# Two-layer transformer trunk with memory attention and gated feed-forward blocks

A Trainium2 kernel in Tile, and a series of changes to it. Each change is traced through the code, then its result is given.

The kernel runs two layers, each with a token mixer, attention over a memory, an output projection and a gated feed-forward block. Weight units of 128 × 1024 arrive by DMA, mostly in `raw` tiles; Scalar and Vector split them, or sums of their blocks, into an F32R high part and a remainder, and TensorE forms most products as three matmuls accumulated in PSUM. The first feed-forward product works on 2 × 2 blocks with seven products per `Quad`: "1" and "2" form `c11`, and "6", "5", "7", "3" and "4" accumulate into `self.b` and `self.c`. Three early quads are prepared during `out_proj`, and the other nineteen run in a loop. Pools with a fixed number of slots per tag hold all tiles; the scheduler derives the semaphores from the tile accesses, and the token-mixing parts fix TensorE's order with `tc.manual_schedule`.

## The inputs

The reference program's inputs, by name, type and shape:

~~~text
x: float32 [1, 1024, 1024]
mem: float32 [1, 256, 1024]
mix_norm: float32 [2, 1024]
mem_norm: float32 [2, 1024]
w_mem_kv: float32 [2, 1024, 512]
w_out: float32 [2, 1024, 1024]
hg_w_in: float32 [1, 1024, 3328]
hg_lb: float32 [3, 768]
hg_onorm: float32 [1, 768]
gm_w_in: float32 [1, 1024, 1792]
gm_ln_g: float32 [1, 768]
gm_ln_b: float32 [1, 768]
gm_ws: float32 [1, 6, 128, 128]
gm_bs: float32 [1, 6, 128]
ffn_norm: float32 [2, 1024]
w_ffn_in: float32 [2, 1024, 5632]
w_ffn_out: float32 [2, 2816, 1024]
final_norm: float32 [1024]
~~~

## The kernel

This version passes the check below. Parts that the changes do not touch are left out, as marked.

~~~python
from contextlib import ExitStack
import numpy as np
import concourse.bass as bass
import concourse.tile as tile
from concourse import mybir
from concourse._compat import with_exitstack
F32 = mybir.dt.float32
F32R = mybir.dt.float32r
U8 = mybir.dt.uint8
AF = mybir.ActivationFunctionType
ALU = mybir.AluOpType
AX = mybir.AxisListType
P = 128
D = 1024
S = 1024
HALF = 512
KB = D // P
D_TOK = 768
D_MEM = 256
HEADS = 6
M = 256
F_BLOCKS = 22
D_FF = F_BLOCKS * P
EPS = 1e-6
LEVELS = 7
MASKED = 5
MAIN_AHEAD = 2
LN_EXP_SET = 6
MEM_TAGS = [
# ... lines 30 to 32 left out
BESIDE = [
# ... lines 34 to 40 left out
ATT_STEPS = {1: 3, 3: 3, 5: 2, 6: 2, 7: 2}
MIX_STEPS = 15
AHEAD_STEP = 9
C_MIX, C_MEMN, C_FFN, C_FIN, C_ON, C_LNG, C_LNB, C_LB = 0, 16, 32, 48, 56, 62, 68, 74
N_COLS = 92
U_KV = [0, 4]
U_V0 = 8
U_HEAD = 14
U_QM = [32, 40]
U_V1 = 34
U_U = 42
U_WO = [48, 56]
U_FI = [64, 130]
U_FO = [108, 174]
N_UNITS = 196
@with_exitstack
def trunk(ctx: ExitStack, tc: tile.TileContext, xT, memT, wu, cols, wT, bs, ident_in, out):
    nc = tc.nc
    const = ctx.enter_context(tc.tile_pool(name="const", bufs=1))
    xp = ctx.enter_context(tc.tile_pool(name="xp", bufs=16))
    hp = ctx.enter_context(tc.tile_pool(name="hp", bufs=32))
    wp = ctx.enter_context(tc.tile_pool(name="wp", bufs=1))
    nrm = ctx.enter_context(tc.tile_pool(name="nrm", bufs=14))
    ps_mm = ctx.enter_context(tc.tile_pool(name="ps_mm", bufs=4, space=bass.MemoryType.PSUM))
    ps_sm = ctx.enter_context(tc.tile_pool(name="ps_sm", bufs=4, space=bass.MemoryType.PSUM))
    dram = ctx.enter_context(tc.tile_pool(name="dram", bufs=1, space=bass.MemoryType.DRAM))
    def mm_ps():
        return ps_mm.tile([P, HALF], F32, name="mm", tag="mm")
    def sm_ps():
        return ps_sm.tile([P, HALF], F32, name="sm", tag="sm")
    cl = const.tile([P, N_COLS], F32, name="cl")
    nc.sync.dma_start(out=cl, in_=cols)
    ones_d = const.tile([P, P], F32, name="ones_d")
    nc.vector.memset(ones_d, 1.0 / D)
    ones_v = const.tile([P, P], F32, name="ones_v")
    nc.vector.memset(ones_v, 1.0 / P)
    eps = const.tile([P, 1], F32, name="eps")
    nc.vector.memset(eps, EPS)
    gn = const.tile([P, C_LNG], F32, name="gn")
    nc.vector.tensor_scalar(gn, cl[:, :C_LNG], -0.5, None, op0=ALU.mult)
    def gain(c):
        return gn[:, c : c + 1]
    order = []
    order += [U_QM[0], U_QM[0] + 1, U_V0, U_V0 + 1]
    order += [U_KV[0] + i for i in range(4)] + [U_KV[1] + i for i in range(4)]
    order += [U_HEAD, U_HEAD + 1]
    for h in range(HEADS):
        for kind, n in BESIDE[h]:
            order += {
                "head": [U_HEAD + 3 * n, U_HEAD + 3 * n + 1],
                "gate": [U_HEAD + 3 * n + 2],
                "values": [U_V0 + 2 * n, U_V0 + 2 * n + 1],
            }[kind]
    order += [U_WO[0] + i for i in range(8)]
    order += [None]
    order += [U_V1 + i for i in range(6)] + [U_QM[1], U_QM[1] + 1] + [U_U + i for i in range(6)]
    order += [U_WO[1] + i for i in range(8)]
    order += [None]
    ready = {}
    state = {"n": 0, "fetched": 0}
    raws, elsewhere = {}, {}
    def fetch_unit():
        u = order[state["fetched"]]
        state["fetched"] += 1
        raws[u] = raw_tile()
        nc.sync.dma_start(out=raws[u], in_=wu[u])
    def load_unit():
        u = order[state["n"]]
        state["n"] += 1
        if u not in raws:
            fetch_unit()
        raw = raws.pop(u)
        halves = [raw[:, i * HALF : (i + 1) * HALF] for i in range(2)]
        ready[u] = [elsewhere[u](x) if u in elsewhere else wsplit(x) for x in halves]
    def raw_tile():
        return wp.tile([P, 1024], F32, name="raw", tag="raw", bufs=3)
    def wsplit(src):
        hi = wp.tile([P, HALF], F32R, name="wh", tag="wh", bufs=9)
        nc.scalar.copy(hi, src)
        lo = wp.tile([P, HALF], F32R, name="wl", tag="wl", bufs=9)
        nc.vector.tensor_tensor(lo, src, hi.bitcast(F32), op=ALU.subtract)
        return hi, lo
    def wcut(w, at, n=P):
        return cut(w[at // HALF], slice(at % HALF, at % HALF + n))
    def unit(u):
        while u not in ready:
            load_unit()
        at = min(order.index(u) + MAIN_AHEAD, len(order) - 1)
        while state["n"] <= at and order[state["n"]] is not None:
            load_unit()
        return ready[u]
    def split(src, pool=hp, tag="h"):
        bufs = {"bufs": 24} if tag == "e" else {}
        hi = pool.tile([P, HALF], F32R, name="hi", tag=tag, **bufs)
        nc.scalar.copy(hi, src)
        lo = pool.tile([P, HALF], F32R, name="lo", tag=tag, **bufs)
        nc.vector.tensor_tensor(lo, src, hi.bitcast(F32), op=ALU.subtract)
        return hi, lo
    def mm3(ps, a, b, first, last):
        (ah, al), (bh, bl) = a, b
        nc.tensor.matmul(ps, ah, bh, start=first, stop=False)
        nc.tensor.matmul(ps, ah, bl, start=False, stop=False)
        nc.tensor.matmul(ps, al, bh, start=False, stop=last)
    def cut(pair, sl):
        return pair[0][:, sl], pair[1][:, sl]
    def fm_unit(u, acts, kbs=range(KB), bank=mm_ps):
        steps = fm_steps(u, acts, kbs, bank)
        ps = next(steps)
        for _ in steps:
            pass
        return ps
    def fm_steps(u, acts, kbs=range(KB), bank=mm_ps):
        w = unit(u)
        ps = bank()
        kbs = list(kbs)
        for i, kb in enumerate(kbs):
            mm3(ps, wcut(w, kb * P), acts[kb], i == 0, i == len(kbs) - 1)
            yield ps
    def ntile(name):
        return nrm.tile([P, HALF], F32, name=name, tag="n")
    def load_log_tables():
        nc.scalar.add_instruction(
            mybir.InstLoadActFuncSet(name=nc.get_next_instruction_name(), act_func_set_id=LN_EXP_SET, ins=[], outs=[])
        )
    class Sum:
        def __init__(self, adder=None, n=HALF, reload=True, pool=nrm, tag="n", bufs=None):
            self.acc, self.tails, self.adder, self.n, self.reload = None, [], adder or nc.gpsimd, n, reload
            self.count = 0
            self.at = (pool, {"tag": tag} if bufs is None else {"tag": tag, "bufs": bufs})
        def add(self, src, last=False):
            if self.acc is None:
                sq = nrm.tile([P, HALF], F32, name="acc", tag="n")[:, : self.n]
            else:
                sq = self.at[0].tile([P, HALF], F32, name="sq", **self.at[1])[:, : self.n]
# ... lines 175 to 183 left out
        def rstd(self):
            ps = sm_ps()[:, : self.n]
            parts = [self.acc] + self.tails
            for i, x in enumerate(parts):
                nc.tensor.matmul(ps, ones_d, x, start=i == 0, stop=i == len(parts) - 1)
            return rsqrt(ps, self.square, self.n)
# ... lines 190 to 200 left out
        def piece(self, sl):
            r = Sum(nc.vector, sl.stop - sl.start, self.reload)
            r.acc = self.acc[:, sl]
            return r
    def spread(r, nt):
        rb = nrm.tile([P, HALF], F32, name="rb", tag="n")[:, : nt * P]
        nc.vector.tensor_copy(rb.rearrange("p (t f) -> p t f", f=P), r.unsqueeze(2).broadcast_to([P, nt, P]))
        ps = sm_ps()[:, : nt * P]
        for t in range(nt):
            nc.tensor.transpose(ps[:, t * P : (t + 1) * P], rb[:, t * P : (t + 1) * P], ident)
        return ps
    def rsqrt(ps, after, n=HALF):
        r = nrm.tile([P, HALF], F32, name="r", tag="n")[:, :n]
        a = nrm.tile([P, HALF], F32, name="a", tag="n")[:, :n]
# ... lines 215 to 224 left out
    def normed(xt, r, col, kbs=range(KB)):
        return [pair for _, pair in normed_split([xt[kb] for kb in kbs], r, [col + kb for kb in kbs], lambda: ntile("hf"))]
    def normed_split(xs, r, cols, place, **where):
        res, before = [], None
        for x, c in zip(xs, cols):
            hf = place()
            nc.vector.scalar_tensor_tensor(hf, x, gain(c), r, op0=ALU.mult, op1=ALU.mult)
            if before is not None:
                res.append((before, split(before, **where)))
            before = hf
        return res + [(before, split(before, **where))]
    load_log_tables()
    xin = [[], []]
    def load_x(half, kb):
        t = xp.tile([P, HALF], F32, name="xin", tag="x")
        nc.sync.dma_start(out=t, in_=xT[kb, half])
        xin[half].append(t)
# ... lines 242 to 251 left out
    ident = const.tile([P, P], F32, name="ident")
# ... lines 253 to 258 left out
    def gained(half):
        acts[half] = []
        for kb in range(KB):
            x = xin[half][kb]
            hi = hp.tile([P, HALF], F32R, name="hi", tag="h")
            nc.scalar.activation(hi, x, AF.Copy, scale=gain(C_MIX + kb))
            lo = hp.tile([P, HALF], F32R, name="lo", tag="h")
# ... lines 266 to 268 left out
    def norms_in(half):
        rt = const.tile([P, 4], F32, name=f"rt{half}")
        nc.vector.tensor_copy(rt, sums[half].rstd_t())
        r = ntile("r")
        nc.scalar.copy(r, spread(rt, 4))
        return r, rt
    gained(0)
    def together(*chains):
        chains = list(chains)
        while chains:
            chains = [c for c in chains if next(c, chains) is not chains]
    kTs = [None, None]
    def attention(layer, pool, qm, b, half, into):
        both = [[], []]
        q, k = split(qm, nrm, "n"), kTs[layer]
        yield
        for tp in range(2):
            pss = [sm_ps() for _ in range(2)]
            for i in range(2):
                t = 2 * tp + i
                for n, (qx, kx) in enumerate(((0, 0), (0, 1), (1, 0))):
                    for j in range(2):
                        hd = slice(j * 64, j * 64 + 64)
                        nc.tensor.matmul(
                            pss[j][:, i * M : (i + 1) * M], q[qx][hd, t * P : (t + 1) * P],
                            k[kx][hd, b * M : (b + 1) * M], start=n == 0, stop=n == 2,
                        )
            yield
            for j, ps in enumerate(pss):
                st = pool.tile([P, 8], F32, name="st", tag="st", bufs=4)
                nc.vector.tensor_reduce(st[:, 0:2], ps.rearrange("p (i m) -> p i m", i=2), axis=AX.X, op=ALU.max)
                nc.vector.tensor_scalar(st[:, 2:4], st[:, 0:2], -0.125, None, op0=ALU.mult)
                pr = pool.tile([P, 2, M], F32, name="pr", tag="pr", bufs=4)
                for i in range(2):
                    nc.scalar.activation(
                        pr[:, i, :], ps[:, i * M : (i + 1) * M], AF.Exp, bias=st[:, 2 + i : 3 + i], scale=0.125,
                        accum_out=st[:, 4 + i : 5 + i],
                    )
                nc.vector.reciprocal(st[:, 6:8], st[:, 4:6])
                for i in range(2):
                    nc.vector.tensor_scalar(pr[:, i, :], pr[:, i, :], st[:, 6 + i : 7 + i], None, op0=ALU.mult)
                both[j].append(pr)
                yield
        turned = []
        for mb in range(2):
            for j in range(2):
                pt = sm_ps()
                for t in range(4):
                    nc.tensor.transpose(
                        pt[:, t * P : (t + 1) * P], both[j][t // 2][:, t % 2, mb * P : (mb + 1) * P], ident
                    )
                pts = ntile("pts") if mb else pool.tile([P, HALF], F32, name="pts", tag="pts", bufs=2)
                nc.scalar.copy(pts, pt)
                turned.append(pts)
                yield
        po = sm_ps()
        for mb in range(2):
            for j in range(2):
                nc.tensor.matmul(
                    po[j * 64 : j * 64 + 64, :], vm[layer][:, mb, b * P + j * 64 : b * P + j * 64 + 64], turned[2 * mb + j],
                    start=(mb == 0), stop=(mb == 1),
                )
        yield
        o = xp.tile([P, HALF], F32, name="mo", tag="x")
        nc.scalar.copy(o, po)
        into[half][6 + b] = o
    def out_proj(layer, ex, heads, x_old, k_order):
        hs = [[None] * KB, [None] * KB]
        for half in range(2):
            for kb in k_order:
                hs[half][kb] = split(heads[half][kb])
        xn = [[None] * KB, [None] * KB]
        sums = [Sum(), Sum()]
        LAG, EARLY = 5, 3
        for d in (2, 3):
            elsewhere[U_WO[layer] + d] = lambda x: split(x, ex, "e")
        seq = [(i, 0) for i in range(LAG)]
        for i in range(KB):
            seq.append((i, 1))
            if i + LAG < KB:
                seq.append((i + LAG, 0))
        a_last = seq.index((KB - 1, 0))
        EARLY_AT = a_last - 2
        for n, (d, half) in enumerate(seq):
            t = xp.tile([P, HALF], F32, name="xn", tag="x")
            tc.keep_in_program_order(nc.sync.dma_start(out=t, in_=x_old[d, half]))
            ps = fm_unit(U_WO[layer] + d, hs[half], k_order)
            nc.vector.tensor_tensor(t, ps, t, op=ALU.add)
            xn[half][d] = t
            sums[half].add(t)
            if n == EARLY_AT:
                quads = [Quad(layer, i, ex) for i in range(EARLY)]
                for name in "12":
                    for q in quads:
                        q.weights(name)
                for q in quads:
                    q.early_sums()
            if n == a_last:
                ra = sums[0].rstd()
        first = normed_split(
            xn[0], ra, [C_FFN + layer * KB + kb for kb in range(KB)],
            lambda: ex.tile([P, HALF], F32, name="hfa", tag="e", bufs=24),
        )
        return xn, first, sums[1], quads
    class Quad:
        def __init__(self, layer, n, early=None):
            u1 = U_FI[layer] + n // 2 * 4 + n % 2
            r1 = raw_tile()
            nc.sync.dma_start(out=r1, in_=wu[u1])
            self.early = early
            self.apart = "" if early is None else ("12", "12", "")[n]
            if early is not None:
                r2 = [early.tile([P, HALF], F32, name="r2", tag="e", bufs=24) for _ in range(2)]
                for i in range(2):
                    nc.sync.dma_start(out=r2[i], in_=wu[u1 + 2][:, i * HALF : (i + 1) * HALF])
                self.a = {"21": r2[0], "22": r2[1]}
            else:
                self.a = {}
            self.a["11"], self.a["12"] = r1[:, :HALF], r1[:, HALF:]
            self.u2, self.w = u1 + 2, {}
        def second(self):
            r2 = raw_tile()
            nc.sync.dma_start(out=r2, in_=wu[self.u2])
            self.a["21"], self.a["22"] = r2[:, :HALF], r2[:, HALF:]
        def early_sums(self):
            a = self.a
            self.weights("4")
            nc.vector.tensor_tensor(a["22"], a["21"], a["22"], op=ALU.add)
            nc.vector.tensor_tensor(a["21"], a["11"], a["21"], op=ALU.subtract)
            nc.vector.tensor_tensor(a["11"], a["22"], a["11"], op=ALU.subtract)
            nc.vector.tensor_tensor(a["12"], a["12"], a["11"], op=ALU.subtract)
            a["5"], a["7"], a["6"], a["3"] = a["22"], a["21"], a["11"], a["12"]
        def sums(self):
            a = self.a
            a["7"] = ntile("s3")
            nc.vector.tensor_tensor(a["7"], a["11"], a["21"], op=ALU.subtract)
            nc.vector.tensor_tensor(a["21"], a["21"], a["22"], op=ALU.add)
            nc.vector.tensor_tensor(a["11"], a["21"], a["11"], op=ALU.subtract)
            nc.vector.tensor_tensor(a["12"], a["12"], a["11"], op=ALU.subtract)
            a["5"], a["6"], a["3"] = a["21"], a["11"], a["12"]
        def weights(self, names):
            for name in names:
                src = self.a[{"1": "11", "2": "12", "4": "22"}.get(name, name)]
                self.w[name] = split(src, self.early, "e") if name in self.apart else wsplit(src)
        def product(self, name, ps, acts, start=False):
            for i in range(4):
                (ah, al), (bh, bl) = cut(self.w[name], slice(i * P, (i + 1) * P)), acts[i]
                for k, (a, b) in enumerate(((ah, bh), (ah, bl), (al, bh))):
                    nc.tensor.matmul(
                        ps, a, b, start=start and i == 0 and k == 0, stop=i == 3 and k == 2, skip_group_check=True
                    )
        def head(self, acts):
            self.head1(acts)
            self.head2(acts)
        def head1(self, acts):
            self.b = mm_ps()
            self.product("1", self.b, acts["1"], True)
            self.c11 = ntile("c11")
            nc.scalar.copy(self.c11, self.b)
        def head2(self, acts, bank=mm_ps):
            a = bank()
            self.product("2", a, acts["2"], True)
            nc.vector.tensor_tensor(self.c11, a, self.c11, op=ALU.add)
        def step(self, name, acts, early=False):
            if name == "3":
                if early:
                    self.c = sm_ps()
                self.product("3", self.c, acts, early)
                if early:
                    self.p = ntile("c22")
                    nc.scalar.copy(self.p, self.c)
                else:
                    nc.vector.tensor_tensor(self.u, self.c, self.u, op=ALU.add)
            elif name == "5":
                if not early:
                    self.c = sm_ps()
                self.product("5", self.c, acts, not early)
                if early:
                    nc.vector.tensor_tensor(self.p, self.c, self.p, op=ALU.subtract)
                else:
                    self.p = ntile("c22")
                    nc.scalar.copy(self.p, self.c)
            elif name == "6":
                self.product("6", self.b, acts)
                self.u = ntile("c12")
                if early:
                    nc.scalar.copy(self.u, self.b)
                    nc.vector.tensor_tensor(self.u, self.c, self.u, op=ALU.add)
                else:
                    nc.scalar.copy(self.u, self.b)
            elif name == "7":
                self.product("7", self.b, acts)
                nc.vector.tensor_tensor(self.p, self.b, self.p, op=ALU.add)
            else:
                self.product("4", self.b, acts)
    def ffn_in(layer, ex, xn, first, rest, quads, hd):
        col = C_FFN + layer * KB
        t = {"1": [first[i][1] for i in range(4)], "2": [first[4 + i][1] for i in range(4)]}
        def normed_b(kb):
            hf = ntile("hfb")
            nc.vector.scalar_tensor_tensor(hf, xn[1][kb], gain(col + kb), r, op0=ALU.mult, op1=ALU.mult)
            return hf
        def ready_b(name):
            if name == "3":
                b22 = [normed_b(4 + i) for i in range(4)]
                t["b22"] = b22
                t["3"] = [split(x) for x in b22]
            elif name == "5":
                t["b12"] = [normed_b(i) for i in range(4)]
                for i in range(4):
                    nc.vector.tensor_tensor(first[i][0], t["b12"][i], first[i][0], op=ALU.subtract)
                t["5"] = [split(first[i][0]) for i in range(4)]
            elif name == "6":
                for i in range(4):
                    nc.vector.tensor_tensor(first[i][0], t["b22"][i], first[i][0], op=ALU.subtract)
                t["6"] = [split(first[i][0], ex, "e") for i in range(4)]
            elif name == "7":
                for i in range(4):
                    nc.vector.tensor_tensor(t["b12"][i], t["b22"][i], t["b12"][i], op=ALU.subtract)
                t["7"] = [split(t["b12"][i], ex, "e") for i in range(4)]
            else:
                t["4"] = []
                for i in range(4):
                    d = ntile("t4")
                    nc.vector.tensor_tensor(d, first[4 + i][0], first[i][0], op=ALU.subtract)
                    t["4"].append(d)
                t["4"] = [split(x, ex, "e") for x in t["4"]]
        def finish(n, q, gate):
            f = n // 2 * 2
            if gate is None:
                q.c21 = ntile("c21")
                for src, dst in ((q.b, q.c21), (q.c11, q.c11), (q.u, q.u), (q.p, q.p)):
                    nc.scalar.activation(dst, src, AF.Silu)
                return
            places = ((q.b, gate.c21, f + 1, 0), (q.c11, gate.c11, f, 0), (q.u, gate.u, f, 1), (q.p, gate.p, f + 1, 1))
            for src, g, block, half in places:
                nc.vector.tensor_tensor(g, src, g, op=ALU.mult)
                nc.sync.dma_start(out=hd[block, half], in_=g)
        early = quads
        for i, q in enumerate(quads):
            q.head1(t)
            if i == 1:
                r = rest.rstd()
        for i, q in enumerate(quads):
            q.head2(t, (mm_ps, sm_ps)[i % 2])
        ahead = iter("35674")
        for _ in range(2):
            name = next(ahead)
            for q in early:
                q.weights(name)
        following = iter("35674")
        ready_b(next(following))
        for name in "35674":
            if name != "4":
                ready_b(next(following))
            for q in early:
                q.step(name, t[name], True)
            then = next(ahead, "4")
            if then != "4":
                for q in early:
                    q.weights(then)
        finish(0, early[0], None)
        finish(1, early[1], early[0])
        finish(2, early[2], None)
        gate = early[2]
        for n in range(len(quads), F_BLOCKS):
            q = Quad(layer, n)
            q.second()
            q.weights("12")
            q.sums()
            q.weights("65734")
            q.head(t)
            for name in "65734":
                q.step(name, t[name])
            finish(n, q, gate)
            gate = q if n % 2 == 0 else None
    def ffn_out(layer, ex, xn, hd, done):
        FH = F_BLOCKS // 2
        LOADS, OPS, CUT = 6, 2, 4
        one, two = slice(0, HALF), slice(HALF, 2 * HALF)
        u0 = U_FO[layer]
        s, t, b12, b22, b21 = ({} for _ in range(5))
        raw, w, h = {}, {}, {}
        sub = lambda o, a, b: nc.vector.tensor_tensor(o, a, b, op=ALU.subtract)
        def hidden(f, half, pool):
            x = pool.tile([P, HALF], F32, name="hid", **({"tag": "h"} if pool is hp else {"tag": "e", "bufs": 24}))
            nc.sync.dma_start(out=x, in_=hd[f, half])
            return x
        def rows(units, cols):
            x = raw_tile().rearrange("p (u c) -> p u c", c=HALF)
            for i, u in enumerate(units):
                nc.sync.dma_start(out=x[:, i], in_=wu[u0 + u][:, cols])
            return [x[:, i] for i in range(len(units))]
        def in_pairs(p, f, cols):
            if f % 2 == 0:
                fs = range(f, min(f + 2, FH))
                for i, r in zip(fs, rows([FH + i for i in fs], cols)):
                    raw[p, i] = r
        def load(p, f):
            if p == "1":
                s[f] = hp.tile([P, HALF], F32, name="s", tag="h")
# ... lines 570 to 611 left out
        block = {"1": (0, 1), "5": (1, 0), "6": (0, 0), "3": (0, 0), "7": (1, 0), "2": (0, 1), "4": (1, 1)}
        def product(p, f, d, start, sl=slice(0, HALF)):
            (ah, al), (bh, bl) = cut(w[p, f], slice(d * P, (d + 1) * P)), cut(h[p, f], sl)
            for k, (a, b) in enumerate(((ah, bh), (ah, bl), (al, bh))):
                nc.tensor.matmul(
                    banks[d][:, sl], a, b, start=start and f == 0 and k == 0, stop=f == FH - 1 and k == 2,
                    skip_group_check=True,
                )
        def add(p, d, total, sl=slice(0, HALF), last=False):
            db, half = block[p]
            x = xn[half][4 * db + d][:, sl]
            nc.vector.tensor_tensor(x, banks[d][:, sl], x, op=ALU.add)
            if total is not None:
                total.add(x, last)
# ... lines 626 to 629 left out
        for n, (p, f) in enumerate(steps):
# ... lines 631 to 665 left out
            if p == "4" and f > 1:
                next(chain, None)
        def second_half():
            for _ in done(1, sums[1].rstd(), slice(0, HALF)):
                pass
        return second_half
    lb = const.tile([P, HEADS], F32, name="lb")
    oml = const.tile([P, HEADS], F32, name="oml")
    lt = const.tile([P, 24], F32, name="lt")
# ... lines 675 to 687 left out
    with tc.tile_pool(name="m0", bufs=1) as mp:
        vt = {}
        def v_steps(pair, halves=(0, 1)):
            ws = [unit(U_V0 + 2 * pair), unit(U_V0 + 2 * pair + 1)]
            for half in halves:
                tiles = [xp.tile([P, HALF], F32, name="v", tag="x") for _ in range(2)]
# ... lines 694 to 710 left out
        def v_pair(pair, halves):
            for _ in v_steps(pair, halves):
                pass
        def memory(layer):
            mh = []
            for i in range(4):
                pair = []
                where = MEM_TAGS[layer][i]
                for tag, bufs in where:
                    n = 2 * HALF // len(where)
                    t = (nrm if tag == "n" else mp).tile([P, n], F32R, name="mh", tag=tag, bufs=bufs)
# ... lines 722 to 732 left out
        for half in range(2):
# ... lines 734 to 737 left out
            for b in range(2):
                t = xp.tile([P, HALF], F32, name="qm", tag="x")
                nc.vector.tensor_tensor(t, pss[b], r, op=ALU.mult)
                qm[b, half] = t
            if half == 0:
# ... lines 743 to 746 left out
                for i in range(4):
                    t = xp.tile([P, HALF], F32, name="memt", tag="x")
# ... lines 749 to 760 left out
        mrt = const.tile([P, 2], F32, name="mrt")
# ... lines 762 to 765 left out
        kvs = dram.tile([2, P, 2, M], F32, name="kvs")
        for layer in range(2):
            mh = mhs[layer]
            if layer == 0:
                mhs[1] = memory(1)
            def macts(kb, c0, n):
                return cut(mh[kb // 2], slice((kb % 2) * M + c0, (kb % 2) * M + c0 + n))
            kt, v = (mp.tile([P, 2, M], F32, name=n, **({} if layer == 0 else {"tag": "pr", "bufs": 4})) for n in ("kt", "vm"))
# ... lines 774 to 793 left out
        mk = mp.tile([P, MASKED, 8, 32], U8, name="mk")
# ... lines 795 to 809 left out
        id64 = mp.tile([P, 64], F32, name="id64")
        nc.vector.tensor_tensor(id64, ident[:, :64], ident[:, 64:], op=ALU.add)
        sc = mp.tile([P, 8, P], F32, name="sc")
# ... lines 813 to 815 left out
        def head_steps(h):
            f = mp.tile([P, S], F32, name="f", tag="f", bufs=2)
            q = mp.tile([P, S], F32, name="q", tag="q", bufs=2)
# ... lines 819 to 846 left out
        def gated(h, half):
            if (h, half) in gates and heads[half][h] is not None:
                o = heads[half][h]
                nc.vector.tensor_tensor(o, o, gates.pop((h, half)), op=ALU.mult)
        NC = S // P
        def head_mix(h):
            f, q = pre[h]
            k = mp.tile([P, S], F32, name="k", tag="k", bufs=1)
            nc.vector.tensor_scalar(k, f, -1.0, 1.0, op0=ALU.mult, op1=ALU.add)
            scd = mp.tile([P, NC, 64], F32, name="scd", tag="scd", bufs=1)
            def halves(ps, m, w):
                view = ps[:, : NC * w].rearrange("p (c t) -> p c t", c=NC)
                for c in range(NC):
                    for at in (0, 64):
                        yield view[at : at + m, c, :], k[:, c * P + at : c * P + at + m], slice(c * P + at, c * P + at + 64)
# ... lines 862 to 871 left out
            def scaled(l, tot):
                n = 1 << l
                nb = S // (2 * n)
                pair = tot[:, : 2 * nb].rearrange("p (b u) -> p b u", u=2)
                for dst, u in ((k, 0), (qd, 1)):
                    view = dst.rearrange("p (b u n) -> p b u n", u=2, n=n)[:, :, u, :]
                    nc.vector.tensor_tensor(
                        view, view, pair[:, :, 1 - u : 2 - u].broadcast_to([P, nb, n]), op=ALU.mult
                    )
            tot = f
            for l in range(LEVELS):
# ... lines 883 to 919 left out
                if l in (0, LEVELS - 1):
                    new = mp.tile([P, nb], F32, name=f"tot{l}", tag=f"tot{l}", bufs=1 if l == 0 else 2)
# ... lines 922 to 936 left out
            def updates(half):
# ... lines 938 to 943 left out
                for c in range(4):
                    cs, n = slice(c * P, (c + 1) * P), 4 * half + c
                    before.append(s)
                    new = mp.tile([P, P], F32, name="s", tag="s", bufs=5)
# ... lines 948 to 952 left out
            def outputs(half):
                v, po = vt[h, half], sm_ps()
                for c in range(4):
                    cs, n = slice(c * P, (c + 1) * P), 4 * half + c
                    if before[n] is not None:
                        nc.tensor.matmul(po[:, cs], before[n], qd[:, n * P : (n + 1) * P], start=True, stop=False)
                    nc.tensor.matmul(po[:, cs], v[:, cs], sc[:, n], start=before[n] is None, stop=True)
                sq = nrm.tile([P, HALF], F32, name="sq", tag="n")
                pos[half] = po, sq, nc.scalar.activation(sq, po, AF.Square)
# ... lines 962 to 980 left out
        def all_beside(h):
            for kind, n in BESIDE[h]:
                yield from {"head": head_steps, "gate": gate_steps, "values": v_steps}[kind](n)
# ... lines 984 to 986 left out
        with tc.manual_schedule(engines={mybir.EngineType.PE}):
            atts = [attention(0, mp, qm[h // 2, h % 2], h // 2, h % 2, heads) for h in range(4)]
            next(atts[0])
            for h in range(HEADS):
# ... lines 991 to 994 left out
                for step in range(MIX_STEPS):
                    if step == AHEAD_STEP and h + 1 < 4:
                        next(atts[h + 1])
                    while spent < per_step * (step + 1):
# ... lines 999 to 1001 left out
                        spent += cost
                    next(mix, None)
                    for _ in range(ATT_STEPS.get(step, 0)):
                        next(att, None)
                for rest in (mix, att, beside):
                    for _ in rest:
                        pass
    xs = dram.tile([KB, 2, P, HALF], F32, name="xs")
    hd = [dram.tile([F_BLOCKS, 2, P, HALF], F32, name=f"hd{i}") for i in range(2)]
    with tc.tile_pool(name="e0", bufs=1) as ex:
        xn, first, rest, quads = out_proj(0, ex, heads, xT, [6, 7, 0, 1, 2, 3, 4, 5])
        ffn_in(0, ex, xn, first, rest, quads, hd[0])
        nxt = [None, None]
        def to_layer1(half, r, sl):
            for d in range(KB):
                nc.sync.dma_start(out=xs[d, half], in_=xn[half][d])
            nxt[half] = []
            for kb in range(KB):
                nxt[half] += normed(xn[half], r, C_MIX + KB, [kb])
                yield
        second_half = ffn_out(0, ex, xn, hd[0], to_layer1)
    acts = nxt
    heads = [[None] * KB, [None] * KB]
    with tc.tile_pool(name="m1", bufs=1) as mp:
        for k, part in enumerate((kT, vm)):
            part[1] = mp.tile([P, 2, M], F32, name=f"kv{k}")
            nc.sync.dma_start(out=part[1], in_=kvs[k])
        kTs[1] = split(kT[1].rearrange("p b m -> p (b m)"), nrm, "n")
        vz = [[mp.tile([P, D_TOK], F32, name="vz", tag="vz", bufs=8) for _ in range(4)] for _ in range(2)]
        bn = nrm.tile([P, HALF], F32, name="bn", tag="n")[:, :144].rearrange("p (t c s) -> p t c s", c=3, s=6)
        for c, half in ((0, 0), (1, 0), (0, 1), (1, 1), (2, 0), (2, 1)):
            ws = [unit(U_V1 + 2 * c), unit(U_V1 + 2 * c + 1)]
            for t in range(4):
                ps = mm_ps()
                for kb in range(KB):
                    mm3(
                        ps[:, :256], cut(acts[half][kb], slice(t * P, (t + 1) * P)),
                        wcut(ws[kb // 4], (kb % 4) * 256, 256), kb == 0, kb == KB - 1,
                    )
                if (c, half, t) == (0, 0, 1):
                    second_half()
                dst = vz[half][t][:, c * 256 : (c + 1) * 256]
                nc.scalar.activation(dst, ps[:, :256], AF.Gelu)
                nc.vector.bn_stats(bn[:, half * 4 + t, c, :], dst)
        wt = mp.tile([P, HEADS, P], F32, name="wt")
        nc.sync.dma_start(out=wt, in_=wT)
        tri = nrm.tile([P, HALF], F32, name="tri", tag="n")[:, :P]
        nc.gpsimd.memset(tri, 1.0)
        nc.gpsimd.affine_select(
            out=tri, in_=tri, pattern=[[1, P]], compare_op=ALU.is_ge, fill=0.0, base=0, channel_multiplier=-1
        )
        nc.vector.tensor_tensor(wt, wt, tri.unsqueeze(1).broadcast_to([P, HEADS, P]), op=ALU.mult)
        bg = mp.tile([P, HEADS, P], F32, name="bg")
        nc.sync.dma_start(out=bg.rearrange("p g t -> p (g t)"), in_=bs.partition_broadcast(P))
        lb128 = mp.tile([P, HEADS], F32, name="lb128")
        nc.vector.tensor_scalar(lb128, cl[:, C_LNB : C_LNB + 6], float(P), None, op0=ALU.mult)
        for i in range(2):
            ps = sm_ps()
            nc.tensor.matmul(ps[:, :384], ones_v, wt[:, 3 * i : 3 * i + 3, :], start=True, stop=True)
            for j in range(3):
# ... lines 1062 to 1064 left out
                )
        qm = {}
        for b in range(2):
            for half in range(2):
                ps = fm_unit(U_QM[1] + b, acts[half])
                t = xp.tile([P, HALF], F32, name="qm", tag="x")
                nc.scalar.copy(t, ps)
                qm[b, half] = t
        mv = mp.tile([P, 8, 2], F32, name="mv")
        for t in range(8):
            nc.vector.bn_aggr(mv[:, t, :], bn[:, t].rearrange("p c s -> p (c s)"))
        va = mp.tile([P, 8], F32, name="va")
        vr = mp.tile([P, 8], F32, name="vr")
# ... lines 1078 to 1083 left out
        nc.vector.tensor_tensor(vr, vr, va, op=ALU.mult)
        sv = [[None] * HEADS, [None] * HEADS]
        for half in range(2):
            for t in range(4):
                n = half * 4 + t
                nc.vector.tensor_scalar(
                    vz[half][t], vz[half][t], mv[:, n, 0:1], vr[:, n : n + 1], op0=ALU.subtract, op1=ALU.mult
                )
            for g in range(HEADS):
                ps = sm_ps()
                for t in range(4):
                    nc.tensor.matmul(
                        ps[:, t * P : (t + 1) * P], vz[half][t][:, g * P : (g + 1) * P], wt[:, g, :],
                        start=True, stop=True,
                    )
                o = xp.tile([P, HALF], F32, name="sv", tag="x")
                nc.vector.scalar_tensor_tensor(
                    o.rearrange("p (n t) -> p n t", n=4), ps.rearrange("p (n t) -> p n t", n=4),
                    cl[:, C_LNG + g : C_LNG + g + 1], bg[:, g, :].unsqueeze(1).broadcast_to([P, 4, P]),
                    op0=ALU.mult, op1=ALU.add,
                )
                sv[half][g] = o
        def u_unit(g, half):
            ps = fm_unit(U_U + g, acts[half])
            u = nrm.tile([P, HALF], F32, name="sq", tag="n")
            nc.scalar.activation(u, ps, AF.Gelu)
            nc.vector.tensor_tensor(sv[half][g], sv[half][g], u, op=ALU.mult)
            heads[half][g] = sv[half][g]
        atts = [attention(1, mp, qm[g // 2, g % 2], g // 2, g % 2, heads) for g in range(4)]
        units = [(g, half) for g in range(HEADS) for half in range(2)]
        next(atts[0])
        with tc.manual_schedule(engines={mybir.EngineType.PE}):
            for g in range(4):
                for _ in range(6):
                    next(atts[g])
                if g < 3:
                    next(atts[g + 1])
                u_unit(*units[3 * g])
                u_unit(*units[3 * g + 1])
                for _ in range(4):
                    next(atts[g])
                u_unit(*units[3 * g + 2])
                for _ in atts[g]:
                    pass
    with tc.tile_pool(name="e1", bufs=1) as ex:
        xn, first, rest, quads = out_proj(1, ex, heads, xs, [6, 7, 0, 1, 2, 3, 4, 5])
        ffn_in(1, ex, xn, first, rest, quads, hd[1])
        def final(half, r, sl):
            for d in range(KB):
                o = xn[half][d][:, sl]
                if half == 0:
                    nc.scalar.activation(o, o, AF.Copy, scale=gain(C_FIN + d))
                    nc.gpsimd.tensor_tensor(o, o, r, op=ALU.mult)
                else:
                    nc.vector.scalar_tensor_tensor(o, o, gain(C_FIN + d), r, op0=ALU.mult, op1=ALU.mult)
                (nc.scalar if half and sl.start and d % 2 else nc.sync).dma_start(out=out[d, half, :, sl], in_=o)
                yield
        ffn_out(1, ex, xn, hd[1], final)
def _cols_unit(w, c0):
    return w[:, c0 : c0 + P].reshape(KB, P, P).transpose(1, 0, 2).reshape(P, 1024)
def _moving_units(w, c0):
    a = w[:, c0 : c0 + 256].reshape(2, 4, P, 256).transpose(0, 2, 1, 3)
    return [a[0].reshape(P, 1024), a[1].reshape(P, 1024)]
def _pack(v):
    f = {k: np.asarray(a) for k, a in v.items()}
    units = []
    for i in range(2):
        w = f["w_mem_kv"][i]
        units += [_cols_unit(w, 0), _cols_unit(w, P)] + _moving_units(w, D_MEM)
    w = f["hg_w_in"][0]
    for p in range(3):
        units += _moving_units(w, 2 * D_TOK + 256 * p)
    for h in range(HEADS):
        for part in (1, 0, 3):
            units.append(_cols_unit(w, part * D_TOK + h * P))
    units += [_cols_unit(w, 4 * D_TOK), _cols_unit(w, 4 * D_TOK + P)]
    w = f["gm_w_in"][0]
    for p in range(3):
        units += _moving_units(w, D_TOK + 256 * p)
    units += [_cols_unit(w, 2 * D_TOK), _cols_unit(w, 2 * D_TOK + P)]
    units += [_cols_unit(w, g * P) for g in range(HEADS)]
    for i in range(2):
        units += [_cols_unit(f["w_out"][i], d * P) for d in range(KB)]
    for i in range(2):
        w = f["w_ffn_in"][i]
        for j in range(F_BLOCKS):
            units += [_cols_unit(w, j * P), _cols_unit(w, D_FF + j * P)]
        units += [f["w_ffn_out"][i][j * P : (j + 1) * P] for j in range(F_BLOCKS)]
    assert len(units) == N_UNITS
    def col(a):
        return a.reshape(-1, P).T
    cols = np.concatenate(
        [col(f[n]) for n in ("mix_norm", "mem_norm", "ffn_norm", "final_norm", "hg_onorm", "gm_ln_g", "gm_ln_b", "hg_lb")],
        axis=1,
    )
    return {
        "xT": f["x"][0].T.reshape(KB, P, 2, HALF).transpose(0, 2, 1, 3),
        "memT": f["mem"][0].T.reshape(4, 2, P, M).transpose(0, 2, 1, 3).reshape(4, P, HALF),
        "wu": np.stack(units),
        "cols": cols,
        "wT": f["gm_ws"][0].transpose(2, 0, 1),
        "bs": f["gm_bs"].reshape(-1),
        "ident": np.eye(P, dtype=np.float32),
    }
def kernel(**inputs):
    import concourse.bacc as _bacc
    from concourse.bass_utils import run_bass_kernel_spmd as _run
    nc = _bacc.Bacc("TRN2", target_bir_lowering=False, num_devices=1, dynamic_dma_scratch_size=1024)
    arrays, args = {}, []
    for name, a in _pack(inputs).items():
        a = np.ascontiguousarray(a)
        arrays[f"in_{name}_dram"] = a
        args.append(nc.dram_tensor(f"in_{name}_dram", a.shape, mybir.dt.from_np(a.dtype), kind="ExternalInput").ap())
    args.append(nc.dram_tensor("out_0_dram", (KB, 2, P, HALF), F32, kind="ExternalOutput").ap())
# ... lines 1198 to 1203 left out
~~~

## The check

Each version is built for the chip and then run in the instruction-level simulator with its race detector on. The run must end, and the outputs must be finite and agree with the reference within bounds. A version can fail by a data race (a PSUM bank conflict among them), a semaphore race, a deadlock, NaN or inf, wrong values, a read of memory that it has not written, or a refusal by the build. The simulator fills memory that was never written with NaN and refuses most reads of bytes that still belong to an earlier tile. Tile gives a tile its slot at its first write; tiles of one tag take their slots in the order in which the code first writes them, while other ready work may be reordered; a deadlock over slots is found when the kernel is built.

## Change 1, to the kernel above

~~~diff
--- before.py
+++ after.py
@@ -490,7 +490,7 @@
                 t["4"] = []
                 for i in range(4):
                     d = ntile("t4")
-                    nc.vector.tensor_tensor(d, first[4 + i][0], first[i][0], op=ALU.subtract)
+                    nc.gpsimd.tensor_tensor(d, first[4 + i][0], first[i][0], op=ALU.subtract)
                     t["4"].append(d)
                 t["4"] = [split(x, ex, "e") for x in t["4"]]
         def finish(n, q, gate):
~~~

The change moves the four subtractions that write the `t4` tiles d in ready_b("4") from the Vector engine to GpSimd. Two things are to be checked: whether `first[4 + i][0]`, `first[i][0]` and `d` all lie in memory that GpSimd can reach, and whether each subtraction reads `first[i][0]` after its last rewrite in ready_b("6") and before its "e" slot passes to another tile.

`first` comes from `normed_split`; item 0 of each entry is an `hfa` tile of `ex`. That pool and `nrm`, which supplies `d`, are opened without `space=`, so all three operands are F32 tiles in SBUF. The Trainium skill (GPSIMD Engine Reference) denies this engine PSUM and gives it an SBUF interface. GpSimd reaches every operand.

`following` yields "3", "5", "6", "7", "4". Branches "5" and "6" rewrite `first[i][0]` on Vector, "7" rewrites `t["b12"]` instead, and no branch writes `first[4 + i][0]`. The read in "4" follows the write in "6" in the code, and the scheduler makes that dependence a wait across the engines; the splits of `d` wait for GpSimd likewise.

A slot is released after all accessors of its tile, the GpSimd read included. `t["6"]`, `t["7"]` and the `hfa` tiles fill 8 + 8 + 8 = 24 "e" slots. The subtractions take only "n" slots, 4 beside nine `c11`, `c22` and `c12` tiles out of 14, so they run and free the eight that `t["4"]` takes.

Verdict: it passes the check.

Result: the version passed the check.

## Change 2, to the kernel above

~~~diff
--- before.py
+++ after.py
@@ -409,7 +409,7 @@
         def weights(self, names):
             for name in names:
                 src = self.a[{"1": "11", "2": "12", "4": "22"}.get(name, name)]
-                self.w[name] = split(src, self.early, "e") if name in self.apart else wsplit(src)
+                self.w[name] = split(src, self.early, "e") if self.early is not None and name in "12" else wsplit(src)
         def product(self, name, ps, acts, start=False):
             for i in range(4):
                 (ah, al), (bh, bl) = cut(self.w[name], slice(i * P, (i + 1) * P)), acts[i]
~~~

The change makes `Quad.weights` place the "1" and "2" splits of every early quad, the third included, in `ex` under tag "e". Two things are to be checked: whether any `hfa` tile that must wait for one of the 24 "e" slots waits only on products that can run without it, and whether names other than "1" and "2", and quads built without `early`, still go to `wsplit`.

Before the `hfa` tiles, tag "e" receives 8 tiles of the projection units 2 and 3, 6 `r2` tiles, and now 3 × 2 × 2 = 12 weight tiles. These are 26, so the last two weight tiles wait for the slots of unit 2. The projection units are last read at `(2, 1)` and `(3, 1)` of `seq`, products that read no quad and no `hfa`. Once they are gone, 6 + 12 = 18 slots are held and 6 remain, so `hfa` 6 and 7 wait.

`head1` of quad 0 multiplies `self.w["1"]` by `t["1"]`, the splits of `hfa` 0 to 3. The last of those splits is written after `hfa` 4, which has a slot, and the splits lie in `hp`. The product takes one "mm" bank, reads neither waiting tile, and is the last reader of two "e" tiles. Their release gives both waiting tiles a slot. No circle forms.

`names` is walked one character at a time, so "3" to "7" fail `name in "12"` and go to `wsplit`. A quad built as `Quad(layer, n)` has `self.early` equal to None, which fails the first test and sends every name there.

Verdict: it passes the check.

Result: the version passed the check.

## Change 3, to the kernel above

~~~diff
--- before.py
+++ after.py
@@ -529,15 +529,18 @@
                     q.weights(then)
         finish(0, early[0], None)
         finish(1, early[1], early[0])
-        finish(2, early[2], None)
-        gate = early[2]
-        for n in range(len(quads), F_BLOCKS):
-            q = Quad(layer, n)
-            q.second()
-            q.weights("12")
-            q.sums()
-            q.weights("65734")
-            q.head(t)
+        gate = None
+        for n in range(2, F_BLOCKS):
+            if n < len(quads):
+                q = quads[n]
+                q.weights("6573")
+            else:
+                q = Quad(layer, n)
+                q.second()
+                q.weights("12")
+                q.sums()
+                q.weights("65734")
+                q.head(t)
             for name in "65734":
                 q.step(name, t[name])
             finish(n, q, gate)
~~~

The change drops `finish(2, early[2], None)` and starts the general loop at quad 2, which takes `quads[2]` with `weights("6573")` and then steps it through "65734". Two things are to be checked: whether each product of `quads[2]` enters `self.b` and `self.c` exactly once, counting the `for q in early` steps, and whether the `self.a` sources and `self.w["4"]` still hold their values when used there.

`early = quads` still lists three quads, and `for q in early` calls `q.step(name, t[name], True)` for each name of "35674". After that loop `quads[2].b` holds P1 + P6 + P7 + P4, P standing for a product. The general loop then takes `quads[2]` through "65734" again. `step` passes no `start` for "6", "7" and "4", and the Trainium skill (PSUM — Partial Sum Buffer) states that such a matmul adds where the bit is set. The bits stay set from product "1", so the bank ends as P1 + 2·P6 + 2·P7 + 2·P4. `self.u` copies the bank after the second P6, and `self.p` adds it after the second P7. `self.c` restarts at step "5" and is right, but `b`, `u` and `p` each carry an extra P4 + P6 + P7.

The sources hold: `early_sums` is the last writer of the `self.a` tiles, later `weights` calls only read them, and `self.w["4"]` keeps its slot until its last product.

`finish(2, q, None)` applies Silu to these sums, and quad 3 multiplies by them, so hidden block 3 and half 1 of block 2 are wrong.

Verdict: it gives wrong values.

Result: the version gave wrong values.

~~~text
output 0 (1, 1024, 1024): relative error 3.980e-01 (under 2e-2 is asked for); farthest at (0, 516, 823): -0.18592627346515656 for 6.875584125518799
~~~

## Change 4, to the kernel above

~~~diff
--- before.py
+++ after.py
@@ -376,7 +376,7 @@
             r1 = raw_tile()
             nc.sync.dma_start(out=r1, in_=wu[u1])
             self.early = early
-            self.apart = "" if early is None else ("12", "12", "")[n]
+            self.apart = "" if early is None else ("124", "12", "")[n]
             if early is not None:
                 r2 = [early.tile([P, HALF], F32, name="r2", tag="e", bufs=24) for _ in range(2)]
                 for i in range(2):
@@ -1103,28 +1103,25 @@
                     op0=ALU.mult, op1=ALU.add,
                 )
                 sv[half][g] = o
-        def u_unit(g, half):
-            ps = fm_unit(U_U + g, acts[half])
-            u = nrm.tile([P, HALF], F32, name="sq", tag="n")
-            nc.scalar.activation(u, ps, AF.Gelu)
-            nc.vector.tensor_tensor(sv[half][g], sv[half][g], u, op=ALU.mult)
-            heads[half][g] = sv[half][g]
-        atts = [attention(1, mp, qm[g // 2, g % 2], g // 2, g % 2, heads) for g in range(4)]
-        units = [(g, half) for g in range(HEADS) for half in range(2)]
-        next(atts[0])
-        with tc.manual_schedule(engines={mybir.EngineType.PE}):
+        def u_units():
+            for g in range(HEADS):
+                for half in range(2):
+                    ps = fm_unit(U_U + g, acts[half])
+                    u = nrm.tile([P, HALF], F32, name="sq", tag="n")
+                    nc.scalar.activation(u, ps, AF.Gelu)
+                    nc.vector.tensor_tensor(sv[half][g], sv[half][g], u, op=ALU.mult)
+                    heads[half][g] = sv[half][g]
+                    yield
+        def attentions():
             for g in range(4):
-                for _ in range(6):
-                    next(atts[g])
-                if g < 3:
-                    next(atts[g + 1])
-                u_unit(*units[3 * g])
-                u_unit(*units[3 * g + 1])
-                for _ in range(4):
-                    next(atts[g])
-                u_unit(*units[3 * g + 2])
-                for _ in atts[g]:
-                    pass
+                yield from attention(1, mp, qm[g // 2, g % 2], g // 2, g % 2, heads)
+        units, steps = u_units(), attentions()
+        for _ in range(2 * HEADS):
+            next(units)
+            for _ in range(4):
+                next(steps, None)
+        for _ in steps:
+            pass
     with tc.tile_pool(name="e1", bufs=1) as ex:
         xn, first, rest, quads = out_proj(1, ex, heads, xs, [6, 7, 0, 1, 2, 3, 4, 5])
         ffn_in(1, ex, xn, first, rest, quads, hd[1])
~~~

The change puts the first early quad's "4" weights under tag "e" and interleaves layer 1's `u_units` and `attentions` without `tc.manual_schedule`. Two things are to be checked: whether the new interleaving leaves no circular wait over `ps_sm` and "n" slots, and whether the 24 "e" slots can hold `t["6"]`, `t["7"]` and `t["4"]` beside `self.w["4"]` until step "4" has run.

`u_units` takes its banks from `mm_ps` through `fm_unit`, and `attentions` runs one attention after another on `sm_ps`. At most two score banks are opened together, and each `sm` bank is emptied by Scalar or Vector without a later `sm` tile. "n" holds two tiles of `kTs[1]`, two of `q`, two `pts` and the `u` in flight: seven of 14 slots. That place holds.

In layer 0, `early_sums` now puts quad 0's `self.w["4"]`, two tiles, under "e", to be last read by its step "4". `t["6"]`, `t["7"]` and `t["4"]` need eight tiles each. With 2 + 8 + 8 = 18 slots taken, six remain: three pairs of `t["4"]`. The high part of the fourth pair finds none.

Step "4" reads all four pairs, so quad 0 cannot finish and `self.w["4"]` stays. `t["6"]` and `t["7"]` are read by every quad to 21. The early quads keep three "mm" banks until `finish`, after step "4"; quad 3's `head1` takes the fourth, and its `head2` gets none. None of the 24 "e" slots is released.

Verdict: it deadlocks.

Result: the version deadlocked.

~~~text
DeadlockException: Deadlock detected!
Tile raw_6066 (needed by I-6067, InstDMACopy from kernel.py::391) is waiting for a slot of tag 'raw' (without tag= or offset=, a tile's tag is its name) of pool 'wp' (bufs=3); all of that tag's slots are held by raw_5923, raw_5925, raw_6064.
Tile s_8575 (needed by I-8576, InstDMACopy from kernel.py::570) is waiting for a slot of tag 'h' of pool 'hp' (bufs=32); all of that tag's slots are held by hi_5395, hi_5401, hi_5407, hi_5413, hi_5419, hi_5425, hi_5431, hi_5435, hi_5569, hi_5573, hi_5577, hi_5581, hi_5597, hi_5601, hi_5605, hi_5609, lo_5397, lo_5403, lo_5409, lo_5415, lo_5421, lo_5427, lo_5433, lo_5437, lo_5571, lo_5575, lo_5579, lo_5583, lo_5599, lo_5603, lo_5607, lo_5611.
[cut]
~~~

## Change 5, to the kernel above

~~~diff
--- before.py
+++ after.py
@@ -1029,20 +1029,36 @@
         kTs[1] = split(kT[1].rearrange("p b m -> p (b m)"), nrm, "n")
         vz = [[mp.tile([P, D_TOK], F32, name="vz", tag="vz", bufs=8) for _ in range(4)] for _ in range(2)]
         bn = nrm.tile([P, HALF], F32, name="bn", tag="n")[:, :144].rearrange("p (t c s) -> p t c s", c=3, s=6)
-        for c, half in ((0, 0), (1, 0), (0, 1), (1, 1), (2, 0), (2, 1)):
-            ws = [unit(U_V1 + 2 * c), unit(U_V1 + 2 * c + 1)]
+        def v_part(ps, half, t, kb, w, at, n):
+            mm3(ps[:, :n], cut(acts[half][kb], slice(t * P, (t + 1) * P)), wcut(w, at, n), kb == 0, kb == KB - 1)
+        def v_out(ps, half, t, c, n):
+            dst = vz[half][t][:, c * 256 : c * 256 + n]
+            nc.scalar.activation(dst, ps[:, :n], AF.Gelu)
+            for i in range(n // 256):
+                nc.vector.bn_stats(bn[:, half * 4 + t, c + i, :], dst[:, i * 256 : (i + 1) * 256])
+        blocks = [sm_ps(), sm_ps(), sm_ps(), mm_ps()]
+        wide = []
+        for i in range(4):
+            wide.append(unit(U_V1 + i))
+            for t in range(4):
+                for kb in (2 * i, 2 * i + 1):
+                    v_part(blocks[t], 0, t, kb, wide[i], (kb % 2) * HALF, HALF)
+                if i == 3:
+                    v_out(blocks[t], 0, t, 0, HALF)
+            if i == 0:
+                second_half()
+        for t in range(4):
+            ps = mm_ps()
+            for kb in range(KB):
+                v_part(ps, 1, t, kb, wide[kb // 2], (kb % 2) * HALF, HALF)
+            v_out(ps, 1, t, 0, HALF)
+        narrow = [unit(U_V1 + 4), unit(U_V1 + 5)]
+        for half in range(2):
             for t in range(4):
                 ps = mm_ps()
                 for kb in range(KB):
-                    mm3(
-                        ps[:, :256], cut(acts[half][kb], slice(t * P, (t + 1) * P)),
-                        wcut(ws[kb // 4], (kb % 4) * 256, 256), kb == 0, kb == KB - 1,
-                    )
-                if (c, half, t) == (0, 0, 1):
-                    second_half()
-                dst = vz[half][t][:, c * 256 : (c + 1) * 256]
-                nc.scalar.activation(dst, ps[:, :256], AF.Gelu)
-                nc.vector.bn_stats(bn[:, half * 4 + t, c, :], dst)
+                    v_part(ps, half, t, kb, narrow[kb // 4], (kb % 4) * 256, 256)
+                v_out(ps, half, t, 2, 256)
         wt = mp.tile([P, HEADS, P], F32, name="wt")
         nc.sync.dma_start(out=wt, in_=wT)
         tri = nrm.tile([P, HALF], F32, name="tri", tag="n")[:, :P]
@@ -1144,6 +1160,9 @@
 def _moving_units(w, c0):
     a = w[:, c0 : c0 + 256].reshape(2, 4, P, 256).transpose(0, 2, 1, 3)
     return [a[0].reshape(P, 1024), a[1].reshape(P, 1024)]
+def _wide_units(w, c0):
+    a = w[:, c0 : c0 + HALF].reshape(4, 2, P, HALF).transpose(0, 2, 1, 3)
+    return [x.reshape(P, 1024) for x in a]
 def _pack(v):
     f = {k: np.asarray(a) for k, a in v.items()}
     units = []
~~~

The change computes layer 1's first 512 V columns from four wide units, the last 256 from two narrow ones, and adds `_wide_units`. Two things are to be checked: whether the data `_pack` stores at `U_V1` to `U_V1 + 3` has the layout `v_part` reads, and whether the PSUM, `wh` and `wl` slots left beside `blocks` and `wide` let `second_half()` and the look-ahead loads proceed.

`v_part` reads `wide[i]` as two row blocks, kb = 2i and 2i + 1, each 512 V columns wide. `_pack` still fills these places by `units += _moving_units(w, D_TOK + 256 * p)`, and no printed line calls `_wide_units`. A moving unit holds four row blocks of 256 columns: `U_V1` has kb 0 to 3 and `U_V1 + 1` kb 4 to 7 of columns 0 to 255, and the next two units hold columns 256 to 511. For kb 0, columns 256 to 511 therefore meet the rows of kb 1 for columns 0 to 255. Of sixteen blocks (kb by column half), only kb 0 with the first half and kb 7 with the second match. The layout does not fit.

`blocks` takes three "sm" banks and one "mm" bank. `rstd` in `second_half()` opens one "sm" bank, the fourth. `wide` holds 8 of 9 `wh` and `wl` slots; look-ahead splits that lack a slot wait for the half 1 products, which need `wide`, `acts[1]` and "mm" banks. Nothing blocks there.

The kernel ends, but 512 of the 768 V columns are sums over mismatched weights, and finite wrong values reach the output.

Verdict: it gives wrong values.

Result: the version gave wrong values.

~~~text
output 0 (1, 1024, 1024): relative error 4.163e-01 (under 2e-2 is asked for); farthest at (0, 510, 994): -2.5238847732543945 for 6.068702220916748
~~~
